# A change to a kernel

A Trainium2 kernel in raw Bass. Each change is traced through the code before it is run; then its result is given, and at the end why.

## The inputs

From the reference program:

~~~python
D_MODEL = 2048
BATCH = 1
SEQ = 512
DEPTH = 1
GRID_W = 64
CTX_LEN = 256
Q_BLOCK = 128
HEAD_DIM = 128
BRANCH_W = 512
N_BRANCHES = 4
MIX_W = N_BRANCHES * BRANCH_W
A_HEADS = 4
A_KV_HEADS = 2
B_HEADS = 4
NA_KH = 8
NA_KW = 16
C_HEADS = 4
C_KV_HEADS = 2
WINDOW = 128
D_HEADS = 4
MLA_KV_RANK = 512
MLA_NOPE = 128
MLA_ROPE = 64
MLA_V = 128
MLA_QK = MLA_NOPE + MLA_ROPE
ROPE_THETA = 10000.0
EPS = 1e-6
IN_SPLITS = (
    A_HEADS * HEAD_DIM, A_KV_HEADS * HEAD_DIM, A_KV_HEADS * HEAD_DIM, BRANCH_W,
    B_HEADS * HEAD_DIM, B_HEADS * HEAD_DIM, B_HEADS * HEAD_DIM, BRANCH_W,
    C_HEADS * HEAD_DIM, C_KV_HEADS * HEAD_DIM, C_KV_HEADS * HEAD_DIM, BRANCH_W,
    D_HEADS * MLA_QK, MLA_KV_RANK, MLA_ROPE, BRANCH_W,
)
IN_COLS = sum(IN_SPLITS)
DEPTH_2 = 2
POOL_WINDOWS = (2, 4, 8, 16)
POOL_GROUPS = len(POOL_WINDOWS)
POOL_WIDTH = D_MODEL // 2
POOL_GC = POOL_WIDTH // POOL_GROUPS
DSA_HEADS = 16
DSA_HEAD_DIM = 64
DSA_WIDTH = DSA_HEADS * DSA_HEAD_DIM
def setup_inputs(seed=0):
    out = dict(first_inputs(seed))
    for name, value in second_inputs(seed + 1).items():
        if name != "x":
            out[name + "_2"] = value
    return out
def setup_inputs(seed=0):
    import zlib
    import numpy as np
    out = dict(_drawn_inputs(seed))
    spreads = {}
    factors = {'ctx': 4.438,
     'norm_g': 8.0,
     'b_ada': 8.0,
     'a_q_g': 8.0,
     'a_k_g': 8.0,
     'b_q_g': 8.0,
     'b_k_g': 8.0,
     'b_rpb': 8.0,
     'c_q_g': 8.0,
     'c_k_g': 8.0,
     'c_sink': 8.0,
     'd_q_g': 8.0,
     'd_k_g': 8.0,
     'd_kv_g': 8.0,
     'd_w_uk': 7.342,
     'even_norm_2': 4.371,
     'even_pool_scale_2': 8.0,
     'even_q_gain_2': 8.0,
     'even_k_gain_2': 8.0,
     'odd_norm_2': 8.0,
     'odd_q_gain_2': 8.0,
     'odd_k_gain_2': 8.0,
     'odd_sinks_2': 50.979}
    for name, (base, spread) in spreads.items():
        noise = np.random.default_rng([zlib.crc32(name.encode()), seed]).standard_normal(out[name].shape)
        drawn = base * np.exp(spread * noise) if base else spread * noise
        out[name] = jnp.asarray(drawn.astype(out[name].dtype))
    for name, factor in factors.items():
        out[name] = (out[name] * factor).astype(out[name].dtype)
    return out
~~~

## The kernel

This version passes the check below. Parts that the changes do not touch are left out, as marked.

~~~python
from contextlib import ExitStack
import numpy as np
import concourse.bass as bass
from concourse import mybir
F32 = mybir.dt.float32
F32R = mybir.dt.float32r
ALU = mybir.AluOpType
ACT = mybir.ActivationFunctionType
AX = mybir.AxisListType.X
P = 128
D = 2048
KT = D // P
HALF = KT // 2
SEQ, CTX = 512, 256
TOK = SEQ + CTX
# ... lines 16 to 50 left out
    half = np.arange(P) // 64
# ... lines 52 to 96 left out
        self.dst, self.j, self.width, self.layer = dst, j, width, layer
# ... lines 98 to 107 left out
def keys(mixer, qt):
    return TOK if mixer != "c" else CTX + P * (3 if 0 < qt < QT - 1 else 2)
class Links:
# ... lines 111 to 117 left out
    def link(self, ins):
        self.done(ins)
        self.wait()
def plan():
# ... lines 122 to 185 left out
    def after(kind, w, col, j, layer=0, dst=None, gain=None, hooks=(), rounds=0):
        G = Group(kind, gain=gain, dst=dst, j=j, layer=layer)
        G.js, G.src, G.phase = j % 2, (w, col), 2
        G.t, G.g, G.r, G.c = len(late), count["g"], count["r"], count["c"]
        G.rs, G.cs = G.r % 2, G.c % 2
        for n in "grc":
            count[n] += 1
        G.raw_free, G.acc_free = raw_free[G.r - 2], acc_free[G.c - 2]
        G.dmas = 3 if kind == "ikw" else 1
        landed[G.rs] += 16 * G.dmas
        G.landed = landed[G.rs]
        raw_free.append(("lo_done", 2 * G.g + 2))
        acc_free.append(("taken", G.t + 1))
        if kind in ("norm", "kvn"):
            G.norm = turn["norm"]
            turn["norm"] += 1
        if kind == "silu":
            turn["silu"] += 1
        if kind in ("norm", "kvn", "silu", "plain", "ikw"):
            G.y = len(gated) % 2
            G.gate_before = gated[-2] if len(gated) > 1 else 0
            gated.append(turn["silu"] if kind == "silu" else 0)
        G.hooks, G.rounds = hooks, rounds
        if late:
            late[-1].next = G
        late.append(G)
    turn, gated = dict(norm=0, silu=0), []
# ... lines 213 to 216 left out
        order.append((name, dict(kw, total=dict(count))))
# ... lines 218 to 221 left out
    def mixer(m, c0, heads_kv, rotate):
        q, k = f"{m}_q", f"{m}_k"
        keys = [group("norm", "w_in", c0 + 512 + P * j, n=TOK, gain=k, rotate=rotate, dst="K", j=j)
                for j in range(heads_kv)]
        values = lambda: [group("plain", "w_in", c0 + 512 + P * (heads_kv + j), n=TOK, j=j, dst="V",
                                width=P * heads_kv) for j in range(heads_kv)]
# ... lines 228 to 258 left out
    for m, c0, kv, rotate in (("a", A0, 2, True), ("b", B0, 4, False), ("c", C0, 2, True)):
        run(mixer(m, c0, kv, rotate), fill=0 if m == "a" else None)
# ... lines 261 to 268 left out
    kn, vn, both = [], [], []
# ... lines 270 to 327 left out
def dsa_tiles():
    made = []
    for j in range(8):
        made.append(j)
        if j >= 1:
            made.append(7 + j)
    made.append(15)
    return made
def build(nc, T, out):
    order, tail = plan()
    K1 = 1024
    base = 16512
    top = [0]
    def at(name, cols, off, dt=F32, rows=P):
        top[0] = max(top[0], off + 4 * cols)
        assert off + 4 * cols <= nc.sbuf_usable_end - base, name
        return nc.alloc_sbuf_tensor_at(name, [rows, cols], dt, offset=base + off)
# ... lines 345 to 371 left out
    MX, NG, SM, RI, ES = (const(n, 8) for n in ("row_max", "neg_max", "row_sum", "row_inv", "sink_exp"))
# ... lines 373 to 375 left out
    Q, K = at("q_t", 4 * SEQ, 136 * K1), at("k_t", 4 * TOK, 144 * K1)
    V, VA = at("v_nat", 6 * 512, 156 * K1), at("v_nat_ac", 6 * 256, 150 * K1)
    GADA = [at(f"gate_ring{s}", KT * P, (156 + 8 * s) * K1) for s in range(2)]
    QR = at("q_rope", 2 * SEQ, 168 * K1)
# ... lines 380 to 386 stand in the diff
    SQL1, SQH1, SQHD = (at(n, TOK, off * K1, F32R) for n, off in (("staged1_lo", 193), ("staged1_hi", 190), ("staged1_hi_d", 163)))
    XN1, TMP1 = at("normed1", TOK, 199 * K1), at("rotated1", SEQ, 202 * K1)
# ... lines 389 to 397 left out
    KD, VD = at("k_latent", 4 * TOK, 8 * K1), at("v_latent", 6 * 512, 20 * K1)
# ... lines 399 to 404 left out
    LNG, LSM, LRI = (at(n, 16, 200 * K1 + 256 + 64 * i) for i, n in enumerate(("u_neg_max", "u_sum", "u_inv")))
# ... lines 406 to 426 left out
    P2 = [at(f"p2_{qt}", 2 * P * (qt + 1), off * K1) for qt, off in enumerate((173, 170, 197, 174))]
# ... lines 428 to 443 left out
    with ExitStack() as ctx:
        ACC = ctx.enter_context(nc.psum_tensor("acc", [P, 2, 1024], F32))
        SSQ = ctx.enter_context(nc.psum_tensor("ssq", [P, 1024], F32))
        AUX = ctx.enter_context(nc.psum_tensor("aux", [P, 1024], F32))
        S = {n: ctx.enter_context(nc.semaphore(n)) for n in (
# ... lines 449 to 452 left out
            "ada_mm", "ada_row", "ada_turned", "ada_cols", "gate_part", "gate_taken",
            "bias_turned", "bias_taken", "gate_acc", "raw_out", "raw_act", "gb_saved", "gb_in", "gate_silu",
# ... lines 455 to 461 stand in the diff
            "fin_turned", "fin_copied",
            "i_scored", "i_relu", "i_acc",
            "d_scored", "d_picked", "d_max", "d_exp", "d_inv", "d_norm", "d_turned", "d_pt0", "d_pt1", "d_out", "d_fin",
            "w_scored", "w_max", "w_exp", "w_inv", "w_norm", "w_turned", "w_pt0", "w_pt1", "w_out", "w_fin")}
        def need(eng, name, value):
            if isinstance(value, int) and value <= 0:
                return
            eng.wait_ge(S[name], value)
# ... lines 470 to 497 left out
        for n, (name, G) in enumerate(flat):
# ... lines 499 to 502 left out
        stream = [(n, G) for n, (name, G) in enumerate(flat) if G is not None]
        for (n, G), (m, H) in zip(stream, stream[1:]):
            between = [name for name, _ in flat[n + 1:m] if name != "attend"]
            if G.split and H.split and not between:
                G.next, H.primed = H, True
        for n, (name, item) in enumerate(order):
# ... lines 509 to 550 left out
        bank = lambda b, n=512: ACC[:, b // 2, 512 * (b % 2):512 * (b % 2) + n]
# ... lines 552 to 556 left out
        FIRST_U = {"a": 0, "b": 16, "c": 32, "d": 48}
# ... lines 558 to 564 left out
        def _(sp):
# ... lines 566 to 599 left out
            def step(G, prev, prev2):
# ... lines 601 to 612 left out
                for g in G.gate_loads:
# ... lines 614 to 619 left out
                    else:
                        sp.wait_ge(S["out_done"], FIRST_U["b"] + 16)
# ... lines 622 to 669 left out
        def _(act):
            A = nc.scalar
            def start(item):
# ... lines 673 to 694 left out
                def ada_row(chunk):
# ... lines 696 to 698 left out
                    A.activation(ktile(AROW, b, 512), AUX[:, 512 * b:512 * b + 512], ACT.Copy).then_inc(S["ada_row"], 1)
# ... lines 700 to 749 left out
            def nbr(h):
                for r in range(2):
                    act.dma_start(
                        TB[h % 2][64 * r:64 * r + 64, :].rearrange("p (v c) -> p v c", c=GRID_W),
                        bass.AP(rpb_d.tensor, GRID_W + h * RPB_H * RPB_W + (1 - r) * RPB_W + 15,
                                [[RPB_FLAT - 1, GRID_W], [RPB_W, 14], [1, GRID_W]])).then_inc(S[f"nb{h % 2}"], 16)
# ... lines 756 to 847 left out
            def attend(item):
                m = item["mixer"]
                U0 = FIRST_U[m]
                def own_hi(h):
                    act.wait_ge(S["out_done"], U0 + 4 * h + 4)
                    A.activation(h3(0, 12 + h), ktile(OT, 12 + h, SEQ), ACT.Copy).then_inc(S["od_hi"], 1)
                def exp(n):
                    u = U0 + n
                    nk = keys(m, n % 4)
                    act.wait_ge(S["neg_ready"], u + 1)
                    if m == "c" and n == 0:
                        act.wait_ge(S["bias_turned"], 6)
                    c = u % 8
                    need(act, "t_ready", u - 1)
                    src = ACC[:, slot(item, u), 0:nk] if m in "ad" else PB[u % 2][:, 0:nk]
                    e = A.activation(PB[u % 2][:, 0:nk], src, ACT.Exp, bias=NG[:, c:c + 1],
# ... lines 864 to 870 stand in the diff
                w = NDIST + NDIST_W
                if m == "a":
# ... lines 873 to 883 left out
                        hi(tail[0], half)
                exp(0)
# ... lines 886 to 896 stand in the diff
                    if m == "d":
                        if 2 <= n < 14:
# ... lines 899 to 905 left out
                act.wait_ge(S["out_done"], U0 + 16)
# ... lines 907 to 909 left out
            def index(s):
                j, qt = IDX_UNITS[s]
                nk = P * (qt + 1)
                bank = (AUX, SSQ)[s % 2][:].rearrange("p (h n) -> p h n", n=512)[:, :, 0:nk]
# ... lines 914 to 958 left out
            def late(item):
                unit = dict(index=index, dsa=dsa, swa=swa)
                def after(G):
                    if G is None:
                        return
                    if G.kind in ("norm", "kvn"):
                        SQ, RS = scratch(G)
                        act.wait_ge(S["sq_summed"], G.norm + 1)
                        need(act, "normed", G.norm)
                        A.activation(RS[:], SSQ[:, 0:SEQ], ACT.Sqrt, bias=EPS_T[:], scale=1.0 / 64)\
                         .then_inc(S["std_made"], 1)
                    if G.kind == "wout" and G.j == KT - 1:
                        act.wait_ge(S["x_total"], 1 + G.layer)
                        A.activation(RSN[:], SSQ[:, 0:SEQ], ACT.Sqrt, bias=EPS_T[:], scale=1.0 / D)\
                         .then_inc(S["x_std"], 1)
                    if G.kind == "final":
                        send(G)
# ... lines 976 to 998 left out
                for G in item["groups"]:
                    early, middle, end = parts(G)
# ... lines 1001 to 1033 left out
        def _(pool):
# ... lines 1035 to 1067 left out
            def step(G, prev, prev2):
# ... lines 1069 to 1091 left out
                if G.chore == "clear":
                    pool.wait_ge(S["out_done"], FIRST_U["b"] + 16)
# ... lines 1094 to 1097 left out
            def add_columns(h):
                tb = TB[h % 2][:].rearrange("p (v c) -> p v c", c=GRID_W)
                pool.wait_ge(S[f"nb{h % 2}"], 32 * (h // 2 + 1))
                G_.tensor_tensor(tb, tb, COLM.unsqueeze(1).to_broadcast([P, 14, GRID_W]), ALU.add)\
                  .then_inc(S["bias_ready"], 1)
            step.eng = pool
            def attend(item):
                m = item["mixer"]
                U0 = FIRST_U[m]
# ... lines 1107 to 1117 left out
                pool.wait_ge(S["out_done"], U0 + 16)
            def pick(s):
                j, qt = DSA_UNITS[s]
                if qt == 0:
                    return
                nk = P * (qt + 1)
# ... lines 1124 to 1129 stand in the diff
                p = P2[qt][:].rearrange("p (h n) -> p h n", n=nk)
                first = 2 * j % 4
                both = TR[:].rearrange("p (h n) -> p h n", n=SEQ)[:, first:first + 2, SEQ - nk:SEQ]
                sel = SEL[:, (qt - 1) * SEQ:(qt - 1) * SEQ + nk].unsqueeze(1).to_broadcast([P, 2, nk])
                G_.tensor_tensor(p, both, sel, ALU.add).then_inc(S["d_picked"], 1)
# ... lines 1135 to 1161 left out
            def late(item):
                unit = dict(index=lambda s: None, dsa=dsa, swa=swa)
                for G in item["groups"]:
                    early, middle, end = parts(G)
                    for _, name, s in early:
# ... lines 1167 to 1169 left out
                    for _, name, s in middle:
# ... lines 1171 to 1179 left out
                    if G.kind == "wout":
# ... lines 1181 to 1184 left out
                        else:
                            pool.wait_ge(S["sum_done"], n)
                            G_.tensor_tensor(SUMN[:], SUMN[:], SQN[:], ALU.add).then_inc(S["sum_done"], 1)
# ... lines 1188 to 1191 left out
        def _(dve):
            Vv = nc.vector
            L = Links(dve, S["dve_link"])
            def start(item):
# ... lines 1196 to 1230 left out
                def dist_table():
                    dve.wait_ge(S["rb_in"], 48)
                    dve.wait_ge(S["rb_mm"], 1)
                    Vv.tensor_tensor(DTAB[:, 0:NDIST], SSQ[0:BIAS_HEADS, 0:NDIST], DMASK[:, 0:NDIST],
                                     ALU.add).then_inc(S["rb_tab"], 1)
                    Vv.tensor_tensor(DTAB[:, NDIST:NDIST + NDIST_W], SSQ[0:BIAS_HEADS, NDIST - NDIST_W:NDIST],
                                     DMASK[:, NDIST:NDIST + NDIST_W], ALU.add).then_inc(S["rb_tab"], 1)
# ... lines 1238 to 1244 left out
                def full(c):
                    dve.wait_ge(S["half_done"], 2 * item["blocks"][4 + c].g + 2)
                    for k in range(4 * c, 4 * c + 4):
                        Vv.tensor_tensor(lat(X6, k), lat(H1L, k).bitcast(F32), lat(H1H, k).bitcast(F32),
                                         ALU.add).then_inc(S["h_sum"], 1)
# ... lines 1250 to 1297 left out
            def norm(G):
# ... lines 1299 to 1305 left out
                Vv.reciprocal(RS, RS).then_inc(S["rs_done"], 1)
# ... lines 1307 to 1342 left out
            def rotate(G):
# ... lines 1344 to 1346 left out
                if G.kind != "norm":
                    need(dve, "table_in", 16)
                    need(dve, "perm_done", G.perm + 1)
                    Vv.tensor_tensor(TMP, AUX[:, 0:SEQ], sin, ALU.mult).then_inc(S["aux_free"], 1)
# ... lines 1351 to 1358 left out
                Vv.tensor_tensor(dst, dst, TMP, ALU.add).then_inc(S["rope_done"], 1)
# ... lines 1360 to 1401 left out
            def masked_max(psum, bias, pb, first, c, c2):
                return Vv.tensor_tensor_reduce(out=pb, in0=psum, in1=bias, scale=1.0, scalar=first, op0=ALU.add,
                                               op1=ALU.max, accum_out=MX[:, c2:c2 + 1])
            def attend(item):
                m = item["mixer"]
                U0 = FIRST_U[m]
                def gates():
# ... lines 1409 to 1415 left out
                    Vv.tensor_tensor(ADA[:, 4 * KT:6 * KT].rearrange("p (g b) -> p g b", b=2),
                                     SSQ[:, 960:960 + n].rearrange("p (g b) -> p g b", b=2),
                                     COLS[:, COL["b_ada"] + 2 * KT:COL["b_ada"] + 3 * KT].unsqueeze(2)
                                     .to_broadcast([P, KT, 2]), ALU.add).then_inc(S["gate_taken"], 1)
                def maxima(n):
                    u, h, qt = U0 + n, n // 4, n % 4
                    c, s = u % 8, ACC[:, slot(item, u), :]
                    pb = PB[u % 2]
                    dve.wait_ge(S["s_ready"], u + 1)
                    if m in "ad":
                        Vv.tensor_reduce(NG[:, c:c + 1], s[:, 0:TOK], AX, ALU.max, negate=True)\
                          .then_inc(S["neg_ready"], 1)
                        return
                    need(dve, "t_ready", u - 1)
                    if m == "b":
                        dve.wait_ge(S["bias_ready"], h + 1)
                        a = (6 - 2 * qt) * GRID_W
                        L.link(masked_max(s[:, 0:SEQ], TB[h % 2][:, a:a + SEQ], pb[:, 0:SEQ], NEG, c, c))
                        lat, first = SEQ, NEG
                    else:
                        lat = keys(m, qt) - CTX
                        a = P if qt == 0 else 0
                        sink = COLS[:, COL["c_sink"] + h:COL["c_sink"] + h + 1]
                        L.link(masked_max(s[:, 0:lat], WIN[:, a:a + lat], pb[:, 0:lat], sink, c, c))
# ... lines 1440 to 1451 stand in the diff
                                     ALU.subtract).then_inc(S["od_lo"], 1)
# ... lines 1453 to 1476 stand in the diff
                dve.wait_ge(S["out_done"], U0 + 16)
            def index(s):
# ... lines 1479 to 1482 left out
                for half in range(2):
# ... lines 1484 to 1487 left out
                    else:
                        if half:
                            dve.wait_ge(S["i_acc"], 2 * s + 1)
                        e = Vv.scalar_tensor_tensor(out=sc, in0=r, scalar=w, in1=sc, op0=ALU.mult, op1=ALU.add)
# ... lines 1492 to 1494 left out
            def topk_start():
                dve.wait_ge(S["i_acc"], 48)
                dve.wait_ge(S["table_in"], 32)
                for t in range(3):
                    d = IDX[:, (t + 1) * SEQ + (t + 1) * P:(t + 1) * SEQ + (t + 2) * P]
                    L.done(Vv.tensor_tensor(d, d, TRI[:], ALU.add))
                L.wait()
                for t in range(3):
                    L.done(Vv.tensor_copy(wk[t], score[t]))
                L.wait()
            def topk_round():
                for t in range(3):
                    L.done(Vv.max(M8[:, 8 * t:8 * t + 8], wk[t]))
                L.wait()
                for t in range(3):
                    L.done(Vv.match_replace(wk[t], M8[:, 8 * t:8 * t + 8], wk[t], -3.0e38))
                L.wait()
            def topk_end():
                for t in range(3):
                    L.done(Vv.tensor_tensor(wk[t], wk[t], score[t], ALU.is_equal))
                L.wait()
# ... lines 1516 to 1523 left out
            def dsa(s):
                if 1 <= s <= 32:
                    c = 2 * ((s - 1) % 8)
                    dve.wait_ge(S["d_exp"], s)
                    Vv.reciprocal(LRI[:, c:c + 2], LSM[:, c:c + 2]).then_inc(S["d_inv"], 1)
                if s >= 4:
# ... lines 1530 to 1534 left out
                    Vv.tensor_tensor(o, AUX[:, (u % 2) * 512:(u % 2) * 512 + P], o, ALU.mult).then_inc(S["d_fin"], 1)
# ... lines 1536 to 1559 left out
            def swa(s):
                if 1 <= s <= 32:
                    c = 4 * ((s - 1) % 4)
                    dve.wait_ge(S["w_exp"], s)
                    Vv.reciprocal(LRI[:, c:c + 4], LSM[:, c:c + 4]).then_inc(S["w_inv"], 1)
                if s >= 3:
# ... lines 1566 to 1570 left out
                    Vv.tensor_tensor(o, AUX[:, (u % 2) * 512:(u % 2) * 512 + 256], o, ALU.mult).then_inc(S["w_fin"], 1)
                if s < 32:
                    j, tp = SWA_UNITS[s]
                    need(dve, "w_turned", 2 * (s - 3) + 2)
                    if s == 0:
                        dve.wait_ge(S["normed"], 27)
# ... lines 1577 to 1599 left out
            def late(item):
                unit = dict(index=index, dsa=dsa, swa=swa)
                def take(G):
# ... lines 1603 to 1617 left out
                    if k == "final":
                        dve.wait_ge(S[f"xl{j // 4}"], 96)
                        need(dve, "fin_turned", j - 1)
                        Vv.tensor_tensor(FIN[G.js][:], a, ktile(X, j, SEQ), ALU.add).then_inc(S["taken"], 1)
# ... lines 1622 to 1638 left out
                def after(G):
# ... lines 1640 to 1642 left out
                    if k == "wout":
# ... lines 1644 to 1650 left out
                        if G.j == KT - 1:
                            dve.wait_ge(S["x_std"], 1 + G.layer)
                            Vv.reciprocal(RSN[:], RSN[:]).then_inc(S["rstd_ready"], 1)
                    elif k == "ikw":
                        dve.wait_ge(S["y_turned"], 1)
                        L.done(Vv.tensor_copy(ONESR[:], ONES64[:]))
                        Vv.tensor_scalar(IW[:], AUX[:, 0:64], 1.0 / 32, None, ALU.mult).then_inc(S["y_copied"], 1)
# ... lines 1658 to 1664 left out
                    elif k == "final":
                        dve.wait_ge(S["fin_turned"], G.j + 1)
                        need(dve, f"out{G.js}", 16 * (G.j // 2))
                        Vv.tensor_copy(FOUT[G.js][:], AUX[:, 512 * G.js:512 * G.js + 512]).then_inc(S["fin_copied"], 1)
                    elif k in ("norm", "kvn"):
                        SQ, RS = scratch(G)
                        y = Y[G.y]
                        if k == "kvn":
                            dve.wait_ge(S["y_turned"], 2)
                            Vv.tensor_copy(V2[:], AUX[:, 0:QT * 64]).then_inc(S["y_copied"], 1)
                        dve.wait_ge(S["std_made"], G.norm + 1)
                        Vv.reciprocal(RS[:], RS[:]).then_inc(S["rs_made"], 1)
# ... lines 1677 to 1692 left out
                        e.then_inc(S["normed"], 1)
                def pool_group(G):
# ... lines 1695 to 1698 left out
                    for step_ in range(w + 1):
                        dst = PS[step_ % 2]
                        L.done(Vv.tensor_copy(dst[:, 0:n], src[:, 0:n]))
                        L.link(Vv.tensor_tensor(dst[:, n:SEQ], src[:, n:SEQ], src[:, 0:SEQ - n], ALU.add))
# ... lines 1703 to 1705 left out
                    L.link(Vv.tensor_tensor(src[:, 0:16], src[:, 0:16], INVC[:, 16 * w:16 * w + 16], ALU.mult))
# ... lines 1707 to 1709 left out
                def pool_out(G):
# ... lines 1711 to 1714 left out
                    for b in range(2):
                        j = G.j - 1 + b
                        o = ktile(OT, j, SEQ)
                        Vv.scalar_tensor_tensor(out=o, in0=AUX[:, b * 512:(b + 1) * 512],
# ... lines 1719 to 1721 left out
                for G in item["groups"]:
                    early, middle, end = parts(G)
                    scores_first = G.kind == "silu" and G.layer == 0 and G.j == 8
                    if not behind(G, prev) and not scores_first:
# ... lines 1726 to 1735 stand in the diff
                    if behind(G, prev):
                        after(prev)
# ... lines 1738 to 1740 left out
                    for _ in range(G.rounds):
# ... lines 1742 to 1744 left out
                    for _, name, s in end:
                        unit[name](s)
                    prev = G
                after(prev)
            walk(step, flush, dict(start=start, attend=attend, late=late))
        @block.tensor
        def _(pe):
            M = nc.tensor
            def mm(out_, lhsT, rhs, start, stop):
                return M.matmul(out_, lhsT, rhs, start=start, stop=stop, skip_group_check=True)
            def turn(out_, in_, rows=slice(0, P)):
                return M.transpose(out_, in_, IDENT[rows, rows])
            def ada_piece(dst, weights, part):
                for k4 in range(4):
                    k = 4 * part + k4
                    e = mm(dst[32 * k4:32 * k4 + 32, :], CS[:, 32 * k:32 * k + 32], ktile(weights, k4, 512),
                           part == 0, part == 3)
                return e
            def start(item):
                pe.wait_ge(S["loaded"], 16 * 3)
                pe.wait_ge(S["cond_ready"], 1)
                def piece(chunk, s):
# ... lines 1767 to 1770 left out
                    ada_piece(AUX[:, 512 * b:512 * b + 512], ktile(ADAR, s, KT * P), s).then_inc(S["ada_mm"], 1)
                def fold(chunk):
# ... lines 1773 to 1776 left out
                    for g in range(4):
                        e = mm(SSQ[:, 768 + 8 * chunk + 2 * g:770 + 8 * chunk + 2 * g],
                               AROW[:, 512 * (chunk % 2) + g * P:512 * (chunk % 2) + (g + 1) * P], FOLD[:], True, True)
                    e.then_inc(S["ada_turned"], 1)
                def x_turn(t):
                    pe.wait_ge(S["x_scaled"], t + 1)
                    for b in range(4):
# ... lines 1784 to 1791 left out
                        for k in range(4 * b, 4 * b + 4):
                            e = turn(bank(b)[:, (k % 4) * P:(k % 4 + 1) * P], XNAT[:, t * D + k * P:t * D + (k + 1) * P])
# ... lines 1794 to 1810 left out
                for n, G in enumerate(item["blocks"]):
                    for half in range(2):
                        pe.wait_ge(S["lo_done"], 2 * G.g + half + 1)
                        pe.wait_ge(S["hs_lo"], 4 * G.j + 2 * half + 2)
                        for j in range(4):
                            if n == 4 and half == 0:
                                pe.wait_ge(S["raw_out"], j + 1)
                            for k2 in range(2):
                                k = 4 * G.j + 2 * half + k2
                                w = slice(512 * k2 + P * j, 512 * k2 + P * (j + 1))
                                for m, (wt, ht) in enumerate(((WH, H1H), (WH, H1L), (WL, H1H))):
                                    e = mm(bank(j), wt[half][:, w], lat(ht, k), k == 0 and m == 0,
# ... lines 1823 to 1833 left out
            def first(G):
# ... lines 1835 to 1837 left out
                if k in ("norm", "qn", "kn", "ckv"):
# ... lines 1839 to 1847 left out
                    for a, b in spans(G.n):
                        more = k in ("qn", "kn")
                        mm(SSQ[:, a:b], ONESR1[:], rounded(G)[:, a:b], k != "ckv" or G.j == 0, False)
                        e = mm(SSQ[:, a:b], ONESR1[:], SQL1[:, a:b], False, (G.j == 3) if k == "ckv" else not more)
                        if more:
                            rows = slice(64 * (G.j % 2), 64 * (G.j % 2) + 64)
                            high, low = (ktile(QRSQH, G.j // 2, SEQ), ktile(QRSQL, G.j // 2, SEQ)) if k == "qn" else (KRSQH, KRSQL)
                            mm(SSQ[:, a:b], ONESR1[rows, :], high[rows, a:b], False, False)
                            e = mm(SSQ[:, a:b], ONESR1[rows, :], low[rows, a:b], False, True)
                    e.then_inc(S["stage_used"], 1)
                elif k == "plain":
                    need(pe, "staged", G.stage + 1)
                    need(pe, "aux_free", G.aux)
                    need(pe, "out_done", G.after_turns)
                    for t in range(G.n // P):
                        e = turn(AUX[:, t * P:(t + 1) * P], SQ[:, t * P:(t + 1) * P])
                    e.then_inc(S["stage_used"], 1)
            def second(G):
                if G is None:
                    return
                if G.rotate and G.kind != "norm":
                    need(pe, "xn_done", G.norm + 1)
                    need(pe, "aux_free", G.aux)
                    src, swap = {"qn": lambda: (ktile(QR, G.j // 2, SEQ), SWAP_D),
                                 "kn": lambda: (ktile(KR, G.j // 2, TOK)[:, 0:SEQ], SWAP_D)}[G.kind]()
                    mm(AUX[:, 0:SEQ], swap[:], src, True, True).then_inc(S["perm_done"], 1)
            def step(G, prev, prev2):
                release(pe, G.acc_free)
                if G.kind == "kn":
                    w = G.weights
                    need(pe, f"raw{w.rs}", w.landed)
                    for k in range(RANK // P):
                        for a, b in spans(TOK):
                            e = mm(acc(G)[:, a:b], RAW[w.rs][:, k * 512 + G.j * P:k * 512 + (G.j + 1) * P],
# ... lines 1882 to 1884 left out
                elif G.kind == "vn":
                    w = G.weights
                    need(pe, f"raw{w.rs}", w.landed)
                    for k in range(RANK // P):
                        e = mm(acc(G, 512), CKV[:, k * TOK + G.j * P:k * TOK + (G.j + 1) * P], ktile(RAW[w.rs], k, 512),
# ... lines 1890 to 1893 left out
                else:
# ... lines 1895 to 1898 left out
                    for half in range(2):
                        need(pe, "lo_done", 2 * G.g + half + 1)
                        for k8 in range(HALF):
                            k = half * HALF + k8
# ... lines 1903 to 1905 left out
                            w = (ktile(WH[half], k8, P), ktile(WL[half], k8, P))
                            for m, (wt, ht) in enumerate(((w[0], hh), (w[0], hl), (w[1], hh))):
# ... lines 1908 to 1915 stand in the diff
                if prev is not None and prev.kind != "kn":
                    second(prev)
# ... lines 1918 to 1920 left out
            def fold_row(r):
                at_, row = (1000 + 8 * r, r) if r < 2 else (960 + 8 * (r - 2), r - 2)
                pe.wait_ge(S["gate_part"], parts_by((3, 7, 23)[min(r, 2)]))
                need(pe, "bias_taken", min(r, 2))
                for j in range(4):
                    e = mm(SSQ[:, at_ + 2 * j:at_ + 2 * j + 2], GROW[:, 512 * row + j * P:512 * row + (j + 1) * P],
# ... lines 1927 to 1940 stand in the diff
                last = item["last"]
                settled(pe, item["total"], ("xn_done", "rope_done"))
                vv, width = (VA, 256) if m in "ac" else (V if m == "b" else VD, 512)
# ... lines 1944 to 1946 left out
                def scores(n):
                    u, h, qt = U0 + n, n // 4, n % 4
                    kv = h // 2 if m in "ac" else h
                    need(pe, "p_ready", u - 1)
                    q = Q[:, h * SEQ + qt * P:h * SEQ + (qt + 1) * P]
                    lo_key, hi_key = (0, SEQ) if m != "c" else (max(0, qt - 1) * P, min(SEQ, (qt + 2) * P))
                    parts, at_ = [], 0
                    for a, b in ((lo_key, hi_key), (SEQ, TOK)):
                        while a < b:
                            w = min(b - a, 512 - at_ % 512)
                            parts.append((at_, a, w))
                            at_, a = at_ + w, a + w
                    for c, key, w in parts:
                        dst = ACC[:, slot(item, u), c:c + w]
                        e = mm(dst, q, kk[:, kv * TOK + key:kv * TOK + key + w], True, m != "d")
                        if m == "d":
# ... lines 1963 to 1973 stand in the diff
                    first(last[1])
                release(pe, last[1].emptied)
# ... lines 1976 to 1978 left out
                if m == "c":
                    pe.wait_ge(S["gate_taken"], 1)
# ... lines 1981 to 2007 stand in the diff
                if s == 0:
                    pe.wait_ge(S["taken"], FIRST_TAKEN["ikw"] + 1)
# ... lines 2010 to 2012 left out
                for half in range(2):
                    rows = slice(64 * half, 64 * half + 64)
                    mm((AUX, SSQ)[s % 2][:, 512 * half:512 * half + nk], IQ[rows, j * SEQ + qt * P:j * SEQ + (qt + 1) * P],
                       IK[rows, 0:nk], True, True).then_inc(S["i_scored"], 1)
            def dsa(s):
                if s >= 4:
# ... lines 2019 to 2023 left out
                    for b in range(qt + 1):
                        for half in range(2):
                            e = mm(AUX[64 * half:64 * half + 64, (u % 2) * 512:(u % 2) * 512 + P], V2[:, b * 64:b * 64 + 64],
                                   PT2[:, half * 512 + b * P:half * 512 + (b + 1) * P], b == 0, b == qt)
                    e.then_inc(S["d_out"], 1)
                if s < 32:
                    j, qt = DSA_UNITS[s]
                    nk = P * (qt + 1)
                    pe.wait_ge(S["normed"], 2 + j)
# ... lines 2033 to 2035 left out
                    for half in range(2):
                        rows = slice(64 * half, 64 * half + 64)
                        mm(ACC[:, half, 512:512 + nk], Q2[rows, j * SEQ + qt * P:j * SEQ + (qt + 1) * P], K2[rows, 0:nk],
                           True, True).then_inc(S["d_scored"], 1)
                if 3 <= s < 35:
# ... lines 2041 to 2046 left out
                    for half in range(2):
                        need(pe, f"d_pt{half}", u)
                        for b in range(qt + 1):
                            e = turn(SSQ[:, half * 512 + b * P:half * 512 + (b + 1) * P],
                                     P2[qt][:, half * nk + b * P:half * nk + (b + 1) * P])
                        e.then_inc(S["d_turned"], 1)
            def swa(s):
                if s >= 3:
# ... lines 2055 to 2061 left out
                    for tl in range(2):
                        t, at_ = 2 * tp + tl, (u % 2) * 512 + tl * P
# ... lines 2064 to 2070 left out
                if s < 32:
                    j, tp = SWA_UNITS[s]
                    pe.wait_ge(S["normed"], 12 + j)
# ... lines 2074 to 2081 left out
                if 2 <= s < 34:
# ... lines 2083 to 2087 left out
                    for half in range(2):
                        need(pe, f"w_pt{half}", u)
                        for b in range(4):
# ... lines 2091 to 2093 left out
                            e = turn(SSQ[:, half * 512 + b * P:half * 512 + (b + 1) * P], P3[u % 3][:, p:p + P])
                        e.then_inc(S["w_turned"], 1)
            def late(item):
                unit = dict(index=index, dsa=dsa, swa=swa)
                def first(G):
                    k = G.kind
                    if k in ("norm", "kvn"):
# ... lines 2101 to 2103 left out
                        mm(SSQ[:, 0:SEQ], ONESR[:], high[:], True, False)
                        mm(SSQ[:, 0:SEQ], ONESR[:], low[:], False, True).then_inc(S["sq_summed"], 1)
                    if k == "kvn":
                        pe.wait_ge(S["py_done"], 8)
                        for t in range(QT):
                            e = turn(AUX[:, t * 64:(t + 1) * 64], Y[G.y][64:128, t * P:(t + 1) * P], slice(64, 128))
                        e.then_inc(S["y_turned"], 1)
                    if k == "ikw":
                        pe.wait_ge(S["taken"], G.t + 1)
                        for t in range(QT):
                            e = turn(AUX[:, t * 16:(t + 1) * 16], Y[G.y][64:80, t * P:(t + 1) * P], slice(64, 80))
                        e.then_inc(S["y_turned"], 1)
                    if k == "plain":
                        pe.wait_ge(S["taken"], G.t + 1)
                        need(pe, "y_copied", 2 + G.j)
                        for t in range(QT):
                            e = turn(AUX[:, t * P:(t + 1) * P], Y[G.y][:, t * P:(t + 1) * P])
                        e.then_inc(S["y_turned"], 1)
                    if k == "wout" and G.j == KT - 1:
                        pe.wait_ge(S["sum_done"], KT * (G.layer + 1))
                        mm(SSQ[:, 0:SEQ], ONES[:], SUMN[:], True, True).then_inc(S["x_total"], 1)
                    if k == "final":
                        final_turn(G)
                def final_turn(G):
                    pe.wait_ge(S["taken"], G.t + 1)
                    need(pe, "fin_copied", G.j - 1)
                    for t in range(QT):
                        e = turn(AUX[:, 512 * G.js + t * P:512 * G.js + (t + 1) * P], FIN[G.js][:, t * P:(t + 1) * P])
                    e.then_inc(S["fin_turned"], 1)
                def second(G):
                    if G.kind == "pin" and G.j % 2:
# ... lines 2135 to 2138 left out
                        for b in range(2):
                            for ct in range(2):
                                at_ = (G.j - 1 + ct) * 256 + b * P
                                e = mm(AUX[:, b * 512:(b + 1) * 512], PW[:, at_:at_ + P], PL[(G.j - 1 + ct) % 4][:],
                                       ct == 0, ct == 1)
                        e.then_inc(S["pool_mm"], 1)
                def x_turn(G):
                    pe.wait_ge(S[f"xl{G.j // 4}"], 64)
                    need(pe, "x_here", G.j - 1)
                    for t in range(QT):
                        e = turn(AUX[:, 512 * G.js + t * P:512 * G.js + (t + 1) * P],
                                 X[:, G.j * SEQ + t * P:G.j * SEQ + (t + 1) * P])
                    e.then_inc(S["x_turned"], 1)
                def h_made(G, k):
# ... lines 2153 to 2164 left out
                for G in item["groups"]:
# ... lines 2166 to 2169 left out
                    for k in range(KT):
                        half, k8 = k // HALF, k % HALF
                        if k8 == 0:
                            pe.wait_ge(S["lo_done"], 2 * G.g + half + 1)
                        h_made(G, k)
                        hh, hl = operands(G, k)
                        for m, (wt, ht) in enumerate(((WH, hh), (WH, hl), (WL, hh))):
# ... lines 2177 to 2184 stand in the diff
                            x_turn(G)
                        if k == KT - 1 and prev is not None:
                            second(prev)
# ... lines 2188 to 2193 left out
def kernel(**inputs):
# ... lines 2195 to 2218 left out
    arrays["cols"] = _np.ascontiguousarray(_np.concatenate([cols[n] for n, _ in COL_LIST], axis=1))
# ... lines 2220 to 2228 left out
~~~

## The check

Each version is built for the chip and then run in the instruction-level simulator with its race detector on. The run must end, and the outputs must be finite and agree with the reference within bounds. A version can fail by a data race, a semaphore race, a deadlock, NaN or inf, wrong values, a read of memory that it has not written, or a refusal by the build. The simulator fills memory that was never written with NaN and refuses most reads of bytes that still belong to an earlier tile.

## Change 1, to the kernel above

~~~diff
--- before.py
+++ after.py
@@ -380,7 +380,6 @@
     GATE = at("gate_t", 4 * SEQ, 172 * K1)
     PB = [at(f"p{s}", TOK, (180 + 3 * s) * K1) for s in range(2)]
     PTS = [at(f"p_t{s}", TOK, (186 + 3 * s) * K1) for s in range(2)]
-    ON = [at(f"o_nat{s}", P, 192 * K1 + 512 * s) for s in range(2)]
     GROW = at("gate_rows", D, 180 * K1)
     CKV = at("ckv_t", 4 * TOK, 180 * K1)
     SQ1, RS1 = at("staged1", TOK, 193 * K1), at("rstd1", TOK, 196 * K1)
@@ -455,7 +454,7 @@
             "scales", "hs_hi", "hs_lo", "h_sum", "hf_hi", "h_full", "hc_ready", "hc_hi", "hc_lo", "half_done", "hi_done", "lo_done", "staged", "stage_used", "sqa_low", "rq_low",
             "std_done", "rs_done", "xn_done", "perm_done", "partner_done", "cos_done", "aux_free", "rope_done", "silu_done",
             "copied", "fp32_done", "pad_clear", "pad_done", "dve_link", "pool_link",
-            "s_ready", "neg_ready", "p_ready", "t_ready", "pt_ready", "o_ready", "on_ready", "turned", "out_done",
+            "s_ready", "neg_ready", "p_ready", "t_ready", "pt_ready", "o_ready", "p_even", "out_done",
             "bias_ready", "o_hi", "o_lo", "od_hi", "od_lo",
             "taken", "xg_hi", "xg_lo", "sq_ready", "sum_done", "rstd_ready", "gated", "sq_made", "sq_low", "sq_summed", "std_made",
             "rs_made", "normed", "y_turned", "y_copied", "pooled", "pool_mm", "py_done", "ot_hi", "ot_lo", "sel_done",
@@ -864,7 +863,7 @@
                                      accum_out=SM[:, c:c + 1])
                     if m == "c":
                         h = n // 4
-                        need(act, "on_ready", u - 7)
+                        need(act, "p_even", u - 7)
                         e = A.activation(ES[:, c:c + 1], NG[:, c:c + 1], ACT.Exp,
                                          bias=COLS[:, COL["c_sink"] + h:COL["c_sink"] + h + 1])
                     e.then_inc(S["p_ready"], 1)
@@ -886,11 +885,11 @@
                 for n in range(16):
                     u = U0 + n
                     nk = keys(m, n % 4)
+                    if n < 15:
+                        exp(n + 1)
                     act.wait_ge(S["t_ready"], u + 1)
                     need(act, "o_ready", u - 1)
                     A.activation(PTS[u % 2][:, 0:nk], SSQ[:, 0:nk], ACT.Copy).then_inc(S["pt_ready"], 1)
-                    if n < 15:
-                        exp(n + 1)
                     if m == "b" and n in (4, 8):
                         act.wait_ge(S["neg_ready"], U0 + n)
                         nbr(n // 4 + 1)
@@ -1124,6 +1123,8 @@
                 need(pool, "d_turned", 2 * (s - 4) + 2)
                 if s < 4:
                     pool.wait_ge(S["sel_done"], 1)
+                if s == 3:
+                    pool.wait_ge(S["normed"], 9)
                 for half in range(2):
                     slot = (2 * j + half) % 4
                     pool.wait_ge(S[f"tb{slot}"], 16 * (j // 2 + 1))
@@ -1440,12 +1441,21 @@
                     L.link(masked_max(s[:, lat:lat + CTX], ZERO, pb[:, lat:lat + CTX], MX[:, c:c + 1], c, (c + 4) % 8))
                     Vv.tensor_scalar(NG[:, c:c + 1], MX[:, (c + 4) % 8:(c + 4) % 8 + 1], -1.0, None, ALU.mult)\
                       .then_inc(S["neg_ready"], 1)
+                def even(n):
+                    u = U0 + n
+                    c, p = u % 8, PB[u % 2][:, 0:keys(m, n % 4)]
+                    dve.wait_ge(S["p_ready"], u + 1)
+                    if m == "c":
+                        L.link(Vv.tensor_tensor(SM[:, c:c + 1], SM[:, c:c + 1], ES[:, c:c + 1], ALU.add))
+                    L.link(Vv.reciprocal(RI[:, c:c + 1], SM[:, c:c + 1]))
+                    Vv.tensor_scalar(p, p, RI[:, c:c + 1], None, ALU.mult).then_inc(S["p_even"], 1)
                 def finish(n):
                     u, h, qt = U0 + n, n // 4, n % 4
-                    dve.wait_ge(S["turned"], u + 1)
+                    dve.wait_ge(S["o_ready"], u + 1)
                     g = GATE[:, h * SEQ + qt * P:h * SEQ + (qt + 1) * P]
                     o = g if m != "d" else OT[:, (12 + h) * SEQ + qt * P:(12 + h) * SEQ + (qt + 1) * P]
-                    Vv.tensor_tensor(o, AUX[:, 512:512 + P], g, ALU.mult).then_inc(S["out_done"], 1)
+                    at_ = 512 * (n % 2)
+                    Vv.tensor_tensor(o, AUX[:, at_:at_ + P], g, ALU.mult).then_inc(S["out_done"], 1)
                 def own_lo(h):
                     dve.wait_ge(S["od_hi"], h + 1)
                     Vv.tensor_tensor(ktile(OTL, 12 + h, SEQ), ktile(OT, 12 + h, SEQ), h3(0, 12 + h).bitcast(F32),
@@ -1453,24 +1463,16 @@
                 maxima(0)
                 side(item["last"][1])
                 gates()
+                even(0)
+                maxima(1)
                 for n in range(16):
-                    u = U0 + n
-                    c = u % 8
                     if n < 15:
-                        maxima(n + 1)
-                    if n:
-                        finish(n - 1)
-                    if m == "d" and n > 4 and n % 4 == 2:
+                        even(n + 1)
+                    if n < 14:
+                        maxima(n + 2)
+                    finish(n)
+                    if m == "d" and n > 4 and n % 4 == 1:
                         own_lo(n // 4 - 1)
-                    dve.wait_ge(S["p_ready"], u + 1)
-                    if m == "c":
-                        L.link(Vv.tensor_tensor(SM[:, c:c + 1], SM[:, c:c + 1], ES[:, c:c + 1], ALU.add))
-                    L.link(Vv.reciprocal(RI[:, c:c + 1], SM[:, c:c + 1]))
-                    dve.wait_ge(S["o_ready"], u + 1)
-                    need(dve, "turned", u - 1)
-                    Vv.tensor_scalar(ON[u % 2][:], AUX[:, 0:P], RI[:, c:c + 1], None, ALU.mult)\
-                      .then_inc(S["on_ready"], 1)
-                finish(15)
                 if m == "d":
                     own_lo(3)
                     return
@@ -1726,10 +1728,10 @@
                         after(prev)
                     for _, name, s in early:
                         unit[name](s)
-                    if scores_first:
-                        after(prev)
-                    for _, name, s in middle:
+                    for n, (_, name, s) in enumerate(middle):
                         unit[name](s)
+                        if scores_first and n == 0:
+                            after(prev)
                     if G.kind == "silu" and G.layer == 0 and G.j >= 8:
                         ot_lo(1, G.j - 8, made.index(G.j - 8) + 1)
                     take(G)
@@ -1908,8 +1910,6 @@
                                 for a, b in spans(G.n):
                                     e = mm(acc(G)[:, a:b], wt, ht[:, k * n + a:k * n + b],
                                            k == 0 and m == 0, k == KT - 1 and m == 2)
-                            if half == 0 and k8 == 1:
-                                finish_turns()
                             if half == 0 and k8 == at_first:
                                 first(prev)
                         e.then_inc(S["half_done"], 1)
@@ -1927,14 +1927,10 @@
                            ONES[:, 0:2], True, True)
                 e.then_inc(S["bias_turned"], 1)
             step.eng = pe
-            held = []
             def flush(prev, prev2):
                 if prev.kind != "plain":
                     first(prev)
                     second(prev)
-            def finish_turns():
-                while held:
-                    held.pop()(15)
             def attend(item):
                 m = item["mixer"]
                 U0 = FIRST_U[m]
@@ -1963,11 +1959,6 @@
                             e = mm(dst, QRP[:, h * SEQ + qt * P:h * SEQ + (qt + 1) * P],
                                    ktile(KR, h // 2, TOK)[:, key:key + w], False, True)
                     e.then_inc(S["s_ready"], 1)
-                def out_turn(n):
-                    u = U0 + n
-                    pe.wait_ge(S["on_ready"], u + 1)
-                    need(pe, "out_done", u)
-                    turn(AUX[:, 512:512 + P], ON[u % 2][:]).then_inc(S["turned"], 1)
                 release(pe, last[0].emptied)
                 scores(0)
                 if last[1].kind == "plain":
@@ -1981,27 +1972,25 @@
                 for n in range(16):
                     u, h, qt = U0 + n, n // 4, n % 4
                     nb = keys(m, qt) // P
-                    pe.wait_ge(S["p_ready"], u + 1)
+                    pe.wait_ge(S["p_even"], u + 1)
                     need(pe, "pt_ready", u)
                     for b in range(nb):
                         e = turn(SSQ[:, b * P:(b + 1) * P], PB[u % 2][:, b * P:(b + 1) * P])
                     e.then_inc(S["t_ready"], 1)
                     if n < 14:
                         scores(n + 2)
-                    if n:
-                        out_turn(n - 1)
                     pe.wait_ge(S["pt_ready"], u + 1)
-                    need(pe, "on_ready", u)
+                    need(pe, "out_done", u - 1)
                     if n == 0:
                         settled(pe, item["total"], ("aux_free", "copied"))
                     kv = h // 2 if m in "ac" else h
                     lat0 = 0 if m != "c" else max(0, qt - 1)
                     for b in range(nb):
                         tile = lat0 + b if b < nb - 2 else QT + b - (nb - 2)
-                        e = mm(AUX[:, 0:P], PTS[u % 2][:, b * P:(b + 1) * P],
-                               vv[:, tile * width + kv * P:tile * width + (kv + 1) * P], b == 0, b == nb - 1)
+                        e = mm(AUX[:, 512 * (n % 2):512 * (n % 2) + P],
+                               vv[:, tile * width + kv * P:tile * width + (kv + 1) * P],
+                               PTS[u % 2][:, b * P:(b + 1) * P], b == 0, b == nb - 1)
                     e.then_inc(S["o_ready"], 1)
-                held.append(out_turn)
             def index(s):
                 j, qt = IDX_UNITS[s]
                 nk = P * (qt + 1)
@@ -2177,8 +2166,6 @@
                             e = mm(acc(G), ktile(wt[half], k8, P), ht, k == 0 and m == 0, k == KT - 1 and m == 2)
                         if k8 == HALF - 1:
                             e.then_inc(S["half_done"], 1)
-                        if k == 1:
-                            finish_turns()
                         if k == at_first and prev is not None:
                             first(prev)
                         if k == 11 and G.kind == "wout" and G.layer == 0:
~~~

### Trace

1. Hunks in order.
 - `ON` (SBUF at 192 KiB) is removed.
 - `turned` and `on_ready` become `p_even`.
 - The ScalarE sink wait is renamed to `p_even`.
 - ScalarE `exp(n + 1)` moves ahead of the `PTS` copy.
 - GpSimd `pick` gains `normed >= 9` at s == 3.
 - VectorE `even` scales `PB` in place. `finish` reads `AUX` bank n % 2.
 - The VectorE attend loop is reordered, and `own_lo` tests n % 4 == 1.
 - `after(prev)` moves behind the first middle unit when `scores_first` holds.
 - `finish_turns`, `held` and `out_turn` go.
 - The PE value matmul swaps operands and writes alternating `AUX` banks.

2. Shapes. `matmul(out, lhsT, rhs)` gives lhsT.T @ rhs. With lhsT = V tile [128 keys, 128 value columns] and rhs = P^T [128 keys, 128 queries], the output is [value column, query]. That is the layout the old `out_turn` produced, and it matches `GATE[:, h*SEQ + qt*P ...]`. The row factor 1/sum was formerly applied per query partition on the output; `even` applies it per query partition of `PB`, where queries are still the partitions. The algebra agrees. Each output is 128 fp32 columns in one bank, and all operands are fp32 SBUF tiles. The VectorE multiply uses a [128, 1] pointer scalar. All legal.

3. First trips of mixer a, U0 = 0.
 - VectorE: `maxima(0)` raises `neg_ready` to 1, then `even(0)` waits for `p_ready` 1.
 - ScalarE `exp(0)` needs only `neg_ready` 1, so `p_ready` reaches 1 and `p_even` reaches 1. `maxima(1)` gives `neg_ready` 2.
 - ScalarE `exp(1)` follows without any earlier copy.
 - PE n = 0: `p_even` 1, transposes, `t_ready` 1, `scores(2)` after `p_ready` 1, then `pt_ready` 1.
 - ScalarE copies after `exp(1)`. PE makes `o_ready` 1.
 - VectorE: `even(1)`, `maxima(2)`, `finish(0)`.
 No cycle.

4. Middle trip n = 6, mixer b or c.
 - VectorE `even(7)` needs `exp(7)`, which needs `neg_ready` of unit 7 (issued in trip 5) and `t_ready` of unit 5.
 - `maxima(8)` overwrites `PB[0]` after `need(dve, "t_ready", u - 1)` with u = U0+8, that is, units through 6. PE transposes unit 6 after `p_even` of unit 6, given in trip 5.
 - `finish(6)` needs `o_ready` of unit 6, whose copy comes after `exp(7)`.
 All available in order.

5. Last trips. n = 13: `even(14)`, `maxima(15)`, `finish(13)`. n = 14: `even(15)`, `finish(14)`. n = 15: `finish(15)`. ScalarE skips `exp(16)`. Sixteen increments of `p_even`, `o_ready` and `out_done` per mixer; the totals match the constants.

6. Is `PB` rewritten while PE reads it? `exp(u)` waits for `t_ready` u - 1, which covers unit u - 2, the previous owner of the slot. PE reads after `p_even` u + 1, carried by the multiply itself. In `even`, `L.link` separates the sum, reciprocal and multiply, which the Trainium skill's VectorE page requires, since its DRAIN does not make a read-after-write safe.

7. Do `SM`, `ES` and `RI` survive? Column u % 8 returns eight units later. `exp(u)` for c waits for `p_even` u - 7 before it writes `ES`, so unit u - 8 is scaled. For `SM`, in c as in the other mixers, `neg_ready` of unit u follows unit u - 8's linked reciprocal on VectorE.

8. `PTS[u % 2]` is copied after `o_ready` u - 1, so the matmul of unit u - 2 is complete. `SSQ` is rewritten after `pt_ready` u. Both waits remain.

9. `AUX` inside a mixer. Unit u writes bank n % 2 after `out_done` u - 1, covering unit u - 2, the last reader of that bank. VectorE then reads one bank while PE writes the other; the skill's PSUM page reports a collision only within one bank and quadrant. The `settled` wait on `aux_free` and `copied` still stands before the first write.

10. `own_lo(0)` now comes in trip 5, after `maxima(7)`. It waits for `od_hi` 1, which needs `out_done` U0 + 4 and ScalarE reaching its `own_hi(0)`; that call's place is left out. In the old loop, `maxima(7)` also preceded `own_lo(0)`, so ScalarE could not pass `exp(8)` before it. In the new loop ScalarE can finish its trip 6 with `neg_ready` of unit 7, `t_ready` of unit 6 and `o_ready` of unit 5. No trip that ScalarE could finish before `own_lo(0)` was lost.

11. Waits removed with `out_turn(15)`: PE no longer waits for all bank-0 readers early in the next group. It leaves attend knowing only `out_done` U0 + 14, so `finish(14)` on bank 0 and `finish(15)` on bank 1 may be open. Who writes `AUX` next? After a, b and c:
 - `plain` waits for `out_done` through `after_turns` and for `staged`.
 - The rotation matmul waits for `xn_done`, whose VectorE producer follows `dve.wait_ge(S["out_done"], U0 + 16)` for groups after attend.

12. After d the first candidate is `x_turn` at k == 11 of `wout` j = 0, writing bank 0. The d heads come at k = 12 to 15, too late to help. Its printed wait is `xl0 >= 64`; the load behind that, and `h_made`, are left out, as are the group waits at the loop head. If one of these carries `out_done` 64 the order holds; otherwise `finish(14)` would be unordered with the transpose. The printed lines do not decide it. For j = 1 the d tiles consumed in group 0 are derived from `out_done` U0 + 16 through `od_hi` and `od_lo`.

13. Does the DSA reordering block? `pick(3)` waits for `normed` 9, and PE's `normed >= 2 + j` puts the last query norm (j = 7) at 9. VectorE raises it in `after(prev)`, now behind one middle unit. If that unit is an early `dsa` step (s below 3), it needs no result of `pick(3)`. The schedule that assigns units to the group is left out. The added wait orders the `P2` write behind that norm, and nothing printed makes a cycle.

14. Names and space. No printed use of `turned`, `on_ready` or `ON` remains, and removing `ON` adds no space.

15. Weighing. The in-loop order, shapes and slots all close. The riskiest new access is the alternating `AUX` bank, closed inside attend by `need(pe, "out_done", u - 1)`. The hand-over from d to `x_turn` in step 12 remains the chief doubt, then the unit order in step 13. Neither is shown to fail, so a pass is forecast.

Verdict before the run: it passes the check (chance of passing: 66 in 100).

### Result

The version failed with a data race.

~~~text
PsumBankConflict: PSUM bank conflict (core 0): PE WRITE(aux) and the earlier DVE READ(aux) both use PSUM bank 6, partitions 0-31, and nothing orders them: the earlier instruction is DVE instruction #703 and engine PE is only synchronized with DVE instructions through #702.
Prior Instruction I-6694 : DVE TensorTensor wait:S[o_ready]>=63 out=[dt.float32@out_t_53_set+7936:[[8192, 128], [1, 128]]] in=[dt.float32@aux_set:[[1024, 128], [1, 128]], dt.float32@gate_t_93_set+1792:[[2048, 128], [1, 128]]] op=AluOpType.mult  update:S[out_done]++1
Current Instruction I-15018 :  PE Matmult wait:S[xl0]>=64 out=[dt.float32@aux_set:[[1024, 128], [1, 128]]] in=[dt.float32@ident_sb_66_set:[[128, 128], [1, 128]], dt.float32@x_t_121_set:[[8192, 128], [1, 128]]] start_tensor_calc=True stop_tensor_calc=True is_transpose=True tile_size=(128, 128) tile_position=(0, 0) 
~~~

## Trying a fix

Step 12 found it. `o_ready >= 63` and `out_t` offset 7936 = 15 * 512 + 256 mark `finish(14)` of mixer d; the matmul on `xl0 >= 64` is the first `x_turn`. Bank 6 needs `out_done` 63, and `finish(15)` needs 64 before the j = 1 transpose.

~~~diff
--- before.py
+++ after.py
@@ -2133,4 +2133,5 @@
                         e.then_inc(S["pool_mm"], 1)
                 def x_turn(G):
+                    pe.wait_ge(S["out_done"], FIRST_U["d"] + 16)
                     pe.wait_ge(S[f"xl{G.j // 4}"], 64)
                     need(pe, "x_here", G.j - 1)
~~~

`out_done` reaches 48 + 16 = 64 at `finish(15)`, and every value matmul it needs is issued before the wait, so the wait is reachable and orders both `AUX` banks for each later writer on PE. No count or space changes. The remaining risk is a hidden second fault: `after(prev)` now follows the first middle unit while `pick(3)` waits for `normed` 9, which could block if that unit needs the pick. Chance of passing: 80 in 100.

The patched version passed the check.

The run confirms the wait on 64; the patched version was not run on a chip. It cures the race. The j = 0 transpose needs only 63, so its chance to overlap `finish(15)` is given up. The feared block behind `after(prev)` did not show, though no run tested that hunk alone. The rotation matmul into `AUX[:, 0:SEQ]` has no printed `out_done` wait; whether `xn_done` covers it is not shown.

## Why change 1 failed

The rule that decides is the message's demand for order per PSUM bank and quadrant. The Trainium skill's PSUM page says that a TensorE write meeting a VectorE read there raises an error and mostly gives wrong read data; whether the two would overlap in time on a chip is not run. Before the change, `out_turn(15)` at k == 1 waited for `on_ready` 64, which covered the last reader of that bank ahead of k == 11.

The trace in hindsight. Step 12 named the very pair and the only printed wait, and it was right that the printed lines do not decide it, since `h_made` and the waits at the loop head are left out. It asked for slightly too much: `out_done` 63 would already order `finish(14)` before the j = 0 transpose. The error is in step 15, which turned that open doubt into a forecast of a pass.

Step 11 had counted rightly that PE leaves with `out_done` U0 + 14 and both finishes open, but it did not tie the removed wait to the place it protected. The diff deletes `if k == 1: finish_turns()` from the late loop, ten k-steps before `x_turn`. No printed line put a wait of that reach back on PE, so the printed code favoured a race.

Step 10 has one slip: ScalarE's copy in trip 6 waits for `o_ready` u - 1, which covers units through 4, not unit 5. Its conclusion does not change, because `finish(5)` has already waited for unit 5. Step 11 took `xn_done` to be raised by VectorE, and no printed line shows which engine raises it. The patched version passed without a new wait there, which does not show what orders that matmul. Step 13's doubt about `pick(3)` was not borne out: the patched version left that order alone and passed.

To carry over. When a change deletes a deferred PE block, list the waits it carried and check each later PE write to the same PSUM bank for one that still covers the last readers, above all when the readers move to alternating banks.
